# A change to a kernel

A Trainium2 kernel in raw Bass. Each change is traced through the code before it is run; then its result is given, and at the end why.

## The inputs

From the reference program:

~~~python
D_MODEL = 1024
BATCH = 1
SEQ = 512
DEPTH = 1
HEAD_DIM = 64
ATTN_HEADS = 8
ATTN_KV_HEADS = 2
ATTN_GROUP = ATTN_HEADS // ATTN_KV_HEADS
RET_HEADS = 8
ATTN_WIDTH = ATTN_HEADS * HEAD_DIM
KV_WIDTH = ATTN_KV_HEADS * HEAD_DIM
RET_WIDTH = RET_HEADS * HEAD_DIM
MIX_WIDTH = ATTN_WIDTH + RET_WIDTH
IN_PROJ = ATTN_WIDTH + 2 * KV_WIDTH + 4 * RET_WIDTH
WINDOW = 128
BLOCK = 128
RET_CHUNK = 128
ROPE_THETA = 10000.0
D_FF = -(-8 * D_MODEL // (3 * 256)) * 256
EPS = 1e-6
NEG_INF = -1e30
D_FF_2 = 2816
MLSTM_HEADS = 4
MLSTM_DQK = 128
MLSTM_DV = 256
MLSTM_CHUNK = 64
CONV_WIDTH = 4
FOX_HEADS = 16
FOX_DH = 64
FOX_BLOCK = 128
N_MOD = 9
MLSTM_QK = MLSTM_HEADS * MLSTM_DQK
MLSTM_V = MLSTM_HEADS * MLSTM_DV
FOX_W = FOX_HEADS * FOX_DH
MIX_SPLITS = (MLSTM_QK, MLSTM_QK, MLSTM_V, MLSTM_V, MLSTM_HEADS, MLSTM_HEADS, FOX_W, FOX_W, FOX_W, FOX_HEADS, D_MODEL, D_MODEL)
MIX_WIDTH_2 = 2 * MLSTM_QK + 2 * MLSTM_V + 2 * MLSTM_HEADS + 3 * FOX_W + FOX_HEADS + 2 * D_MODEL
def setup_inputs(seed=0):
    out = dict(first_inputs(seed))
    for name, value in second_inputs(seed + 1).items():
        if name != "x":
            out[name + "_2"] = value
    return out
def setup_inputs(seed=0):
    import zlib
    import numpy as np
    out = dict(_drawn_inputs(seed))
    spreads = {}
    factors = {'attn_norm_w': 2.814,
     'q_norm_w': 8.0,
     'k_norm_w': 8.0,
     'attn_sink': 8.0,
     'ret_norm_w': 6.735,
     'ffn_norm_w': 4.19,
     'b_ada_2': 4.579,
     'ffn1_norm_g_2': 8.0,
     'mix_norm_g_2': 8.0,
     'conv_b_2': 64.0,
     'mlstm_norm_g_2': 64.0,
     'fox_q_norm_g_2': 8.0,
     'fox_k_norm_g_2': 8.0,
     'ffn2_norm_g_2': 8.0,
     'conv_w_2': 8.0}
    for name, (base, spread) in spreads.items():
        noise = np.random.default_rng([zlib.crc32(name.encode()), seed]).standard_normal(out[name].shape)
        drawn = base * np.exp(spread * noise) if base else spread * noise
        out[name] = __import__('jax').numpy.asarray(drawn.astype(out[name].dtype))
    for name, factor in factors.items():
        out[name] = (out[name] * factor).astype(out[name].dtype)
    return out
~~~

## The kernel

This version passes the check below. Parts that the changes do not touch are left out, as marked.

~~~python
from contextlib import ExitStack
import numpy as np
import concourse.bass as bass
from concourse import mybir
F32 = mybir.dt.float32
F32R = mybir.dt.float32r
BF16 = mybir.dt.bfloat16
ALU = mybir.AluOpType
ACT = mybir.ActivationFunctionType
AX = mybir.AxisListType
P = 128
S = 512
D = 1024
KC = D // P
NB = S // P
DH = 64
# ... lines 17 to 19 left out
WC = KC * P
# ... lines 21 to 27 left out
DV = 256
# ... lines 29 to 35 left out
SLAB = {}
# ... lines 37 to 41 left out
    SLAB[_name], TILE[_name] = _n, _q
# ... lines 43 to 46 left out
for _name, _count in (("attn_norm", KC), ("ffn_norm", KC), ("ffn1_norm", KC), ("mix_norm", KC), ("ffn2_norm", KC),
# ... lines 48 to 50 left out
                      ("fox_q", FH // 2), ("fox_k", FH // 2), ("b_merge", 16), ("sel", MH), ("selp", FH // 2)):
# ... lines 52 to 54 left out
PRIMED = ("act_lo", "ada_acc", "evac0", "evac1", "f_qk", "m_conv", "m_nMd", "m_qk", "m_turned", "m_values",
          "m_weighted", "m_gated", "m_y", "mg", "mg_lo", "norm_sum", "probs_scaled", "rope_out", "row_split", "ssum",
          "w_lo", "x_lo", "y_lo", "yb_lo", "z_lo")
def build(nc, x_in, cols_in, const_in, rel_in, w_in, wd_in, ada_in, c_in, gates_in, out):
    ctx = ExitStack()
    with ctx:
        def sb(name, shape, dt=F32, scope=ctx):
            return scope.enter_context(nc.sbuf_tensor(name, shape, dt))
        sems = {}
        def sem(name):
            if name not in sems:
                sems[name] = ctx.enter_context(nc.semaphore(name))
            return sems[name]
        def primed(count):
            return count + 1
# ... lines 70 to 79 left out
        ident = sb("ident", [P, P])
        ones = sb("ones", [P, P])
        blk = sb("blk", [P, P])
        identb = sb("identb", [P, P], BF16)
        ge = sb("ge", [P, P])
        geb = sb("geb", [P, P], BF16)
        leb = sb("leb", [P, P], BF16)
        ssum = sb("ssum", [P, S])
        sqn = sb("sqn", [P, 2, S])
# ... lines 89 to 95 stand in the diff
        shs = sb("shs", [P, 3, KC, 2], F32R)
        fb = sb("fb", [P, 4])
        ffs = ExitStack()
        acth = sb("acth", [P, FC, S], F32R, ffs)
        actl = sb("actl", [P, FC, S], F32R, ffs)
        gsil = sb("gsil", [P, 2, S], F32, ffs)
        aprod = sb("aprod", [P, 2, S], F32, ffs)
        adaw = sb("adaw", [P, 2, D], F32, ffs)
        crow = sb("crow", [P, D], F32, ffs)
# ... lines 105 to 142 left out
        selp = sb("selp", [P, 2, P], F32R, mix)
        fsp = sb("fsp", [P, S], F32R, mix)
# ... lines 145 to 159 left out
        rden = sb("rden", [P, NB], F32, mls)
# ... lines 161 to 177 left out
        fox = ExitStack()
        fraw = sb("fraw", [P, 2, S], F32, fox)
        fsq = sb("fsq", [P, 2, S], F32, fox)
        frs = sb("frs", [P, 2, S], F32, fox)
        fq = sb("fq", [P, 2, S], F32, fox)
        fk = sb("fk", [P, 2, S], F32, fox)
        fvraw = sb("fvraw", [P, S], F32, fox)
        fv = sb("fv", [P, NB, P], F32, fox)
        fprob = sb("fprob", [P, 2, S], F32, fox)
        fpT = sb("fpT", [P, 2, S], F32, fox)
        ybh = sb("ybh", [P, KC, S], F32R, fox)
        ybl = sb("ybl", [P, KC, S], F32R, fox)
        fox.close()
# ... lines 191 to 195 left out
        mg = sb("mg", [P, 1, S], F32, mix)
        mix.close()
        bank = [ctx.enter_context(nc.psum_tensor(f"bank{i}", [P, S], F32)) for i in range(8)]
        proj = bank[0:2]
        def c1(name, i=0, rows=slice(0, P)):
            if isinstance(i, int):
                return col[rows, COL[name] + i:COL[name] + i + 1]
            return col[rows, bass.ds(i + COL[name], 1)]
# ... lines 204 to 211 stand in the diff
            return max(0, b - 1), min(NB - 1, b + 1)
        def halves(e):
            return slice(e * DH, e * DH + DH), slice(DH - e * DH, P - e * DH)
        def window(k):
            lo, hi = keys(k // 2)
            return (hi - lo + 1) * P
        SINK = 3 * P
        FIRST = {1: "ff0", 2: "ff1", 3: "mlstm", 4: "ff2"}
# ... lines 220 to 227 left out
        def _(sp):
# ... lines 229 to 236 left out
            def load_wide(i, per, n0, k):
                n = n0 - downs_before(n0) + k
                src = w_in[n] if i is None else w_in[bass.ds(i * per + n, 1)].rearrange("a p n -> (a p) n")
                load(n0 + k if i is None else i * per + (n0 + k), (n0 + k) % 2, src, WC)
# ... lines 241 to 253 left out
            def load_const(dst, at, n, name):
                sp.dma_start(dst[:], const_in[:, at:at + n]).then_inc(sem(name), 16)
# ... lines 256 to 308 left out
        def _(pool):
# ... lines 310 to 336 left out
            pool.wait_ge(sem("w_lo"), primed(SLAB["merge"] + 2))
# ... lines 338 to 342 left out
        def _(pe):
            def slab(n, s, b, uses, ih, il, chunks, first=True, last=True, ready=None, part=None):
                lo, hi = part or (0, len(chunks))
# ... lines 346 to 349 left out
                for j in range(lo, hi):
# ... lines 351 to 353 left out
                    W = slice(j * P, j * P + P)
                    for a, (w, v) in enumerate(((whi, ih), (whi, il), (wlo, ih))):
                        mm = nc.tensor.matmul(proj[b][:], w[:, s, W], v[:, k, :], start=first and j == 0 and a == 0,
# ... lines 357 to 359 left out
            def wide(name, i, per, s, ready=None, ih=xh, il=xl, part=None):
                slab(i * per + (SLAB[name] + s), s % 2, s % 2, i * (per // 2) + (TILE[name] + s) // 2, ih, il,
                     range(KC), ready=ready, part=part)
# ... lines 363 to 369 left out
            def unscaled(r, hi, lo, dst, at, j, done, rows=P):
                for k in range(KC):
# ... lines 372 to 383 left out
                    for a, (w, v) in enumerate(((hi, xh), (hi, xl), (lo, xh))):
                        mm = nc.tensor.matmul(dst, w(k), v[:, k, :], start=k == 0 and a == 0, stop=k == KC - 1 and a == 2,
# ... lines 386 to 401 left out
            def transpose_values(src, dst_bank, done):
                for b in range(NB):
                    tr = nc.tensor.transpose(dst_bank[:, b * P:(b + 1) * P], src[:, b * P:(b + 1) * P], ident[:])
                tr.then_inc(sem(done), 1)
            pe.wait_ge(sem("ones"), 1)
            def sums_and_turn(p):
# ... lines 408 to 411 left out
                for e in range(2):
                    H, O = halves(e)
# ... lines 414 to 423 left out
                    pe.wait_ge(sem("probs"), t * 8 + 2 * b)
# ... lines 425 to 441 left out
                    mm.then_inc(sem("scores"), 1)
            def win_turn(t, k):
                pe.wait_ge(sem("probs_scaled"), primed(t * 8 + (k + 1)))
                if k >= 2:
                    pe.wait_ge(sem("pT_copied"), t * 8 + (k - 1))
# ... lines 447 to 450 left out
                for j in range(window(k) // P):
                    tr = nc.tensor.transpose(bank[5 + k % 2][:, j * P:(j + 1) * P], prob[:, k % 2, j * P:(j + 1) * P], ident[:])
                tr.then_inc(sem("pT_ready"), 1)
            def win_values(t, b):
                lo, hi = keys(b)
                pe.wait_ge(sem("pT_copied"), t * 8 + (2 * b + 2))
# ... lines 457 to 461 left out
                for j in range(hi - lo + 1):
                    for e in range(2):
                        H = slice(e * DH, e * DH + DH)
                        mm = nc.tensor.matmul(bank[7][H, b * P:(b + 1) * P], vtok[:, lo + j, H], pT[:, e, j * P:(j + 1) * P],
                                              start=j == 0, stop=j == hi - lo, skip_group_check=True)
                mm.then_inc(sem("values"), 2)
# ... lines 468 to 471 left out
            def ret_keys_turn(t):
                pe.wait_ge(sem("rope_out"), primed(t * 2 + (QT + 2)))
                for b in range(NB):
                    tr = nc.tensor.transpose(bank[5][:, b * P:(b + 1) * P], rkf[:, b * P:(b + 1) * P], ident[:])
                tr.then_inc(sem("ret_kT"), 1)
            def ret_scores():
                for b in range(NB):
                    for e in range(2):
                        H, B = slice(e * DH, e * DH + DH), slice(b * P, (b + 1) * P)
                        mm = nc.tensor.matmul(bank[2 + e][:, B], rkf[H, B], rqf[H, B], start=True, stop=True, skip_group_check=True)
                        if b == NB - 1:
                            mm.then_inc(sem("ret_scores"), 1)
            def ret_states(t):
# ... lines 485 to 487 left out
                for e in range(2):
                    for b in range(NB):
                        mm = nc.tensor.matmul(kv[:, e, :, b], kz[:, b, e, :], rvtok[:, b, e * DH:e * DH + DH], start=True, stop=True,
                                              skip_group_check=True)
                mm.then_inc(sem("ret_kv"), 1)
            def ret_inner(t):
                pe.wait_ge(sem("ret_decayed"), t * 2 + 2)
                for b in range(NB):
                    for e in range(2):
                        H, B = slice(e * DH, e * DH + DH), slice(b * P, (b + 1) * P)
                        nc.tensor.matmul(bank[4][H, B], rvtok[:, b, H], prob[:, e, B], start=b == 0, stop=False, skip_group_check=True)
            def ret_cross(t):
# ... lines 500 to 502 left out
                for c in range(NB):
                    for e in range(2):
                        H, C = slice(e * DH, e * DH + DH), slice(c * P, (c + 1) * P)
                        at = 1 + e * NB * DH + c
                        mm = nc.tensor.matmul(bank[4][H, C], rst[:, at:at + NB * (DH - 1) + 1:NB], qx[:, e, C], start=False,
                                              stop=c == NB - 1, skip_group_check=True)
                mm.then_inc(sem("ret_values"), 1)
# ... lines 510 to 604 left out
            def mlstm_values(hd, b):
                pe.wait_ge(sem("m_weighted"), primed(hd * NB + (b + 1)))
                for c in range(b, NB):
                    mm = nc.tensor.matmul(bank[4 + c][:, 0:DV + 1], sT[:, b % 2, (c - b) * P:(c - b + 1) * P], mv[:, b, :],
                                          start=b == 0, stop=b == c, skip_group_check=True)
                mm.then_inc(sem("m_values"), 1)
            def mlstm_turn_back(hd):
                pe.wait_ge(sem("m_scaled"), hd * NB + NB)
                for j in range(2):
                    for c in range(NB):
                        tr = nc.tensor.transpose(bank[2 + j][:, c * P:(c + 1) * P], hm[:, c, j * P:(j + 1) * P], ident[:])
                    tr.then_inc(sem("m_back"), 1)
            def mlstm_head(hd, first=False):
                head = sel[:, bass.ds(hd, 1), :].rearrange("p a n -> p (a n)")
                for s in range(2, 5):
                    wide("mlstm", hd, 6, s)
# ... lines 621 to 624 left out
                wide("mlstm", hd, 6, 5, part=(0, KC // 2))
                if first:
                    pe.wait_ge(sem("frow"), 1)
                    for b in range(NB):
                        tr = nc.tensor.transpose(bank[6][:, b * 96:(b + 1) * 96], mf[:, b * P:(b + 1) * P], ident[0:96, 0:96])
                    tr.then_inc(sem("m_cols"), 1)
# ... lines 631 to 633 left out
                wide("mlstm", hd, 6, 5, part=(KC // 2, KC))
# ... lines 635 to 644 left out
                        mlstm_scores(hd, b + 2)
                wide("mlstm", hd, 6, 6)
                wide("mlstm", hd, 6, 7, part=(0, 6))
                mlstm_turn_back(hd)
                wide("mlstm", hd, 6, 7, part=(6, KC))
            slab(SLAB["mlstm"] + 1, 1, 1, (TILE["mlstm"] + 1) // 2, xh, xl, range(KC), ready=("x_lo", KC * 2))
            mlstm_head(0, first=True)
            with pe.Fori(0, MH - 1) as i:
                mlstm_head(i + 1)
# ... lines 654 to 691 stand in the diff
                for k in (s - 1, s):
                    pe.wait_ge(sem(f"evac{k % 2}"), primed(i * 3 + (TILE["fox"] + k) // 2 + 1))
            def fox_sums(s):
                for j, dst in enumerate((bank[4], proj[s % 2])):
                    for e in range(2):
                        O, R = halves(e) if j else (halves(e)[0],) * 2
                        nc.tensor.matmul(dst[O, :], blk[R, R], fsq[R, j, :], start=True, stop=True,
                                         skip_group_check=True).then_inc(sem("f_ss"), 1)
            def fox_turn_values(t, i, s):
                pe.wait_ge(sem(f"evac{s % 2}"), primed(i * 3 + (TILE["fox"] + s) // 2 + 1))
                transpose_values(fvraw, bank[4], "f_vT")
# ... lines 703 to 730 stand in the diff
                fox_values(t, NB - 1)
            wide("fox", 0, 6, 2, part=(0, 7))
            fox_squares(0, 1)
            fox_sums(1)
            wide("fox", 0, 6, 2, part=(7, KC))
            pe.wait_ge(sem("f_ln"), 1)
            wide("fox", 0, 6, 3, part=(0, 4))
# ... lines 738 to 743 stand in the diff
                    fox_pair(i, tt)
            fox_pair(FH // 4 - 1, 0)
            fox_pair(FH // 4 - 1, 1, more=False)
            wide("merge", 0, 4, 3, ih=ybh, il=ybl, ready=("yb_lo", 0))
            with pe.Fori(0, KC - 1) as m:
                wide("merge", m, 4, 4)
                wide("merge", m, 4, 5, ih=yah, il=yal)
                wide("merge", m, 4, 6)
                wide("merge", m, 4, 7, ih=ybh, il=ybl)
            with pe.Fori(0, N_OUT // 2) as i:
                for s in range(2):
                    wide("out2", i, 2, s, ih=mgh, il=mgl, ready=("mg_lo", 0))
# ... lines 756 to 758 left out
        def _(act):
            def split(i, per, n0, k, width):
                s = (n0 + k) % 2
                act.wait_ge(sem(f"raw_in{s}"), i * (8 * per) + ((n0 + k) // 2 * 16 + 16))
                if not isinstance(i, int) or i * per + n0 + k >= 2:
                    act.wait_ge(sem("mm_done"), i * per + (n0 + k - 1))
                nc.scalar.activation(whi[:, s, 0:width], raw[:, s, 0:width], ACT.Copy).then_inc(sem("w_hi"), 1)
            def width(name):
                return DC if name.startswith("down") else WC
            def steps(name, per, count, body, after=None, i0=0):
                def ahead_in(i, last):
                    def ahead(k):
                        if last and k >= per - 2:
                            if after:
                                split(0, 2, SLAB[after], k - (per - 2), width(after))
                        else:
                            split(i, per, SLAB[name] + i0 * per + 2, k, width(name))
# ... lines 776 to 785 left out
            def inverse_root(name, i, src, dst, width):
                nc.scalar.activation(dst, src, ACT.Ln, scale=1.0 / width, bias=epsc[:]).then_inc(sem(name + "_ln"), 1)
                act.wait_ge(sem(name + "_ln"), i + 1)
                nc.scalar.activation(dst, dst, ACT.Exp, scale=-0.5).then_inc(sem(name + "_rstd"), 1)
            def z_high(r, m, weight):
                nc.scalar.activation(chunk(xh, m), chunk(h, m), ACT.Identity, scale=weight(m)).then_inc(sem("z_hi"), 1)
            def norm(r, shift=None, splits={}):
                act.wait_ge(sem("norm_sum"), primed(r + 1))
                inverse_root("norm", r, bank[6][:], rstd[:], D)
                for c in range(KC):
# ... lines 796 to 800 left out
                    if shift is None:
                        nc.scalar.activation(xh[:, c, :], tmp[c % 3], ACT.Copy).then_inc(sem("x_hi"), 1)
                        continue
                    sh = modc[:, shift * KC + c:shift * KC + c + 1]
                    nc.scalar.activation(xh[:, c, :], tmp[c % 3], ACT.Identity, bias=sh).then_inc(sem("x_hi"), 1)
# ... lines 806 to 818 left out
            def first_norm():
                act.wait_ge(sem("norm_sum"), primed(1))
                nc.scalar.activation(ssum[:], bank[4][:], ACT.Copy).then_inc(sem("sumx"), 1)
                inverse_root("norm", 0, bank[4][:], rstd[:], D)
            def rope_tile(p):
                matmuls(p + 1)
                act.wait_ge(sem("rope_out"), primed(max(p - 1, 0)))
                for e in range(2):
                    H, O = halves(e)
# ... lines 828 to 831 left out
            def rope_roots(p):
                act.wait_ge(sem("rope_var"), p + 1)
                nc.scalar.activation(rr[:], rr[:], ACT.Ln, scale=1.0 / DH, bias=eps2[:]).then_inc(sem("rope_ln"), 1)
                act.wait_ge(sem("rope_ln"), p + 1)
                nc.scalar.activation(rr[:], rr[:], ACT.Exp, scale=-0.5).then_inc(sem("rope_rstd"), 1)
            def win_exps(t, k):
                e = k % 2
                act.wait_ge(sem("negmax"), t * 8 + (k + 1))
                if k >= 2:
                    act.wait_ge(sem("pT_ready"), t * 8 + (k - 1))
                st = stat[:, e, :]
                W = window(k)
                nc.scalar.activation(prob[:, e, 0:W + 1], bank[2 + e][:, SINK - W:SINK + 1], ACT.Exp, bias=st[:, 1:2],
                                     accum_out=st[:, 2:3]).then_inc(sem("probs"), 1)
            def win_copy(t, k):
                act.wait_ge(sem("pT_ready"), t * 8 + (k + 1))
                if k >= 2:
                    act.wait_ge(sem("values"), t * 8 + (k - 1))
                nc.scalar.activation(pT[:, k % 2, 0:window(k)], bank[5 + k % 2][:, 0:window(k)],
                                     ACT.Copy).then_inc(sem("pT_copied"), 1)
            def ret_bands(t):
                act.wait_ge(sem("decay_log"), t * 4 + 4)
                nc.scalar.activation(band[:], band[:], ACT.Exp).then_inc(sem("decay"), 1)
            def ret_query_decays(t):
                for d in range(2):
                    at = (t * 2 + d) * P
                    nc.scalar.activation(xi[:, at:at + P], rel[:, (2 + d) * P:(3 + d) * P], ACT.Exp,
                                         scale=lgp[:, d * 4 + t:d * 4 + t + 1]).then_inc(sem("ret_consts"), 1)
            def ret_key_decays():
                for d in range(2):
                    H = slice(d * DH, d * DH + DH)
                    nc.scalar.activation(zeta[:, d * RH:(d + 1) * RH], lg[:, d * RH:(d + 1) * RH], ACT.Exp,
                                         scale=rel[:, 4 * P + d:4 * P + d + 1]).then_inc(sem("ret_consts"), 1)
                    nc.scalar.activation(gam[H, :], lg[H, d * RH:(d + 1) * RH], ACT.Exp, scale=float(P)).then_inc(sem("ret_consts"), 1)
# ... lines 866 to 868 left out
            def mixing_step(t, more=True, tail=True):
# ... lines 870 to 883 left out
                act.wait_ge(sem("values"), t * 8 + 8)
                nc.scalar.activation(chunk(yh, t * 2), bank[7][:], ACT.Copy).then_inc(sem("y_hi"), 1)
                split(t, 4, n, 4, WC)
                act.wait_ge(sem("vT"), t + 2)
                nc.scalar.activation(rvtok[:].rearrange("p b n -> p (b n)"), bank[4][:], ACT.Copy).then_inc(sem("vtok"), 1)
# ... lines 889 to 958 left out
            def ff_first(run):
# ... lines 960 to 971 left out
                nc.scalar.activation(chunk(acth, 0), aprod[:, 0, :], ACT.Copy).then_inc(sem("act_hi"), 1)
# ... lines 973 to 976 left out
                nc.scalar.activation(chunk(acth, 1), aprod[:, 1, :], ACT.Copy).then_inc(sem("act_hi"), 1)
# ... lines 978 to 998 left out
            nc.scalar.activation(zg[:], zt[:], ACT.Identity, bias=fb[0:96, 2:3]).then_inc(sem("gates_out"), 1)
            nc.scalar.activation(zi[:], zt[64:64 + MH, :], ACT.Identity, bias=fb[64:64 + MH, 2:3]).then_inc(sem("gates_out"), 1)
            def conv_tile(hd, j, i, s):
                matmuls(i * 6 + (SLAB["mlstm"] + s + 1))
                act.wait_ge(sem("m_conv"), primed(hd * 2))
                nc.scalar.activation(qz[:, j, CONV - 1:], proj[j][:], ACT.Identity,
                                     bias=c1("b_mlstm", i * 6 + s)).then_inc(sem(f"evac{j}"), 1)
                split(i, 6, SLAB["mlstm"], s + 2, WC)
            def mlstm_weight(hd, b):
# ... lines 1008 to 1011 left out
                nc.scalar.activation(Dm[:, b % 2, 0:P], nMd[:, b * P:(b + 1) * P], ACT.Exp, bias=a).then_inc(sem("m_D"), 1)
            def mlstm_head(hd, more=True, first=False):
                n = SLAB["mlstm"]
                for j in range(2):
                    matmuls(hd * 6 + (n + j + 3))
                    act.wait_ge(sem("m_turned"), primed(hd * 2))
                    nc.scalar.activation(mvT[:, j, :], proj[j][:], ACT.Identity,
                                         bias=c1("b_mlstm", hd * 6 + (j + 2))).then_inc(sem(f"evac{j}"), 1)
                    split(hd, 6, n, j + 4, WC)
                if first:
                    act.wait_ge(sem("rows_clear"), 2)
                    act.wait_ge(sem("row_split"), primed(3))
                    for j in range(3):
                        nc.scalar.activation(msM[32 * j:32 * j + MH, :], gsp[0:MH, j, :], ACT.Copy).then_inc(sem("m_rows"), 1)
# ... lines 1026 to 1033 left out
                nc.scalar.activation(so[:, 0, :], proj[0][:], ACT.Identity,
                                     bias=c1("b_mlstm", hd * 6 + 4)).then_inc(sem("evac0"), 1)
                if not first:
                    split(hd, 6, n, 6, WC)
                for j in range(2):
                    act.wait_ge(sem("m_turned"), primed(hd * 2 + (j + 1)))
                    nc.scalar.activation(mv[:, :, j * P:(j + 1) * P], bank[2 + j][:].rearrange("p (b n) -> p b n", b=NB),
                                         ACT.Copy).then_inc(sem("m_v"), 1)
                if first:
                    act.wait_ge(sem("m_cols"), 1)
                    cols = bank[6][:, 0:NB * 96].rearrange("p (b n) -> p b n", b=NB)
                    nc.scalar.activation(acol[:].rearrange("p (b n) -> p b n", b=NB), cols[:, :, 64:64 + MH],
                                         ACT.Copy).then_inc(sem("m_acols"), 1)
# ... lines 1047 to 1050 left out
                nc.scalar.activation(nM[:], bank[4][:], ACT.Copy).then_inc(sem("m_nM"), 1)
# ... lines 1052 to 1058 left out
                nc.scalar.activation(so[:, 1, :], proj[1][:], ACT.Identity,
                                     bias=c1("b_mlstm", hd * 6 + 5)).then_inc(sem("evac1"), 1)
# ... lines 1061 to 1070 left out
                for c in range(NB):
                    spent = Dm[:, c // 2, c % 2 * DV:c % 2 * DV + DV]
                    nc.scalar.activation(spent, bank[4 + c][:, 0:DV], ACT.Square, scale=rden[:, c:c + 1],
# ... lines 1074 to 1076 left out
                if more:
                    conv_tile(hd + 1, 0, hd, 6)
                else:
                    fox_tile(0, 0, 0, 0)
                if more:
                    conv_tile(hd + 1, 1, hd, 7)
                else:
                    fox_tile(0, 0, 1, 1)
                for j in range(2):
                    act.wait_ge(sem("m_gated"), primed(hd * 2 + (j + 1)))
                    nc.scalar.activation(chunk(yah, hd * 2 + j), hn[:, j, :], ACT.Copy).then_inc(sem("m_yhi"), 1)
            def fox_tile(p, i, s, j, later=False):
                matmuls(i * 6 + (SLAB["fox"] + s + 1))
                act.wait_ge(sem("f_qk"), primed(p * 2))
                bias = c1("b_fox", i * 6 + s)
                if j:
                    for e in range(2):
                        H, O = halves(e)
                        nc.scalar.activation(fsq[O, 1, :], proj[s % 2][H, :], ACT.Square, bias=c1("b_fox", i * 6 + s, rows=H))
                else:
                    nc.scalar.activation(fsq[:, 0, :], proj[s % 2][:], ACT.Square, bias=bias)
                nc.scalar.activation(fraw[:, j, :], proj[s % 2][:], ACT.Identity, bias=bias).then_inc(sem(f"evac{s % 2}"), 1)
                if not later:
                    split(i, 6, SLAB["fox"], s + 2, WC)
            act.wait_ge(sem("pads"), 1)
            conv_tile(0, 1, 0, 1)
            act.wait_ge(sem("g_abs"), 1)
            nc.scalar.activation(zt[0:48, :], zt[0:48, :], ACT.Exp, scale=-1.0).then_inc(sem("g_exp"), 1)
            act.wait_ge(sem("g_exp"), 1)
            nc.scalar.activation(zt[0:48, :], zt[0:48, :], ACT.Ln, bias=ones[0:48, 0:1]).then_inc(sem("g_ln"), 1)
            mlstm_head(0, first=True)
            with act.Fori(0, MH - 2) as i:
                mlstm_head(i + 1)
# ... lines 1110 to 1121 stand in the diff
                act.wait_ge(sem("values"), t * 8 + (UA + k - 1))
                nc.scalar.activation(fpT[:, k % 2, 0:W], bank[5 + k % 2][:, 0:W], ACT.Copy).then_inc(sem("pT_copied"), 1)
            def fox_values(i, s):
                matmuls(i * 6 + (SLAB["fox"] + s + 1))
                nc.scalar.activation(fvraw[:], proj[s % 2][:], ACT.Identity,
                                     bias=c1("b_fox", i * 6 + s)).then_inc(sem(f"evac{s % 2}"), 1)
            def fox_log(p, s, j):
                act.wait_ge(sem("f_ss"), p * 4 + 4)
                nc.scalar.activation(frs[:, j, :], (bank[4], proj[s % 2])[j][:], ACT.Ln, scale=1.0 / DH,
                                     bias=epsc[:]).then_inc(sem("f_ln"), 1)
            def fox_root(p, j):
                act.wait_ge(sem("f_ln"), p * 2 + (2 - j))
                nc.scalar.activation(frs[:, j, :], frs[:, j, :], ACT.Exp, scale=-0.5).then_inc(sem("f_rstd"), 1)
            def merge_tile(j):
                matmuls(SLAB["merge"] + j + 1)
                if j == 1:
                    nc.scalar.activation(br[:, 0, :], proj[1][:], ACT.Copy).then_inc(sem("evac1"), 1)
# ... lines 1139 to 1186 stand in the diff
            fox_pair(FH // 4 - 1, 0)
            fox_pair(FH // 4 - 1, 1, more=False)
            def merge_high(m):
                act.wait_ge(sem("mg"), primed(m + 1))
                nc.scalar.activation(chunk(mgh, m), mg[:, 0, :], ACT.Copy).then_inc(sem("mg_hi"), 1)
            def merge_step(i, ahead):
                n = SLAB["merge"] + 4
                for j in range(2):
                    matmuls(i * 4 + (n + 2 * j + 1))
                    act.wait_ge(sem("evac1"), primed(i * 2 + (TILE["merge"] // 2 + j + 1)))
                    nc.scalar.activation(sg[:, j, :], proj[0][:], ACT.Sigmoid,
                                         bias=c1("b_merge", i * 2 + (j + 2))).then_inc(sem("evac0"), 1)
# ... lines 1199 to 1202 left out
            act.wait_ge(sem("evac0"), primed(TILE["merge"] // 2 + 2))
            for j in range(2):
                nc.scalar.activation(sg[:, j, :], sg[:, j, :], ACT.Sigmoid).then_inc(sem("mg_sig"), 1)
            matmuls(SLAB["merge"] + 4)
            split(0, 4, SLAB["merge"], 5, WC)
            merge_high(0)
            steps("merge", 4, KC - 1, merge_step, "out2", i0=1)
# ... lines 1210 to 1215 left out
        def _(dve):
# ... lines 1217 to 1219 left out
            def weight_low(i, per, n0, k):
                n = n0 + k
                dve.wait_ge(sem("w_lo"), primed(i * per + n))
                dve.wait_ge(sem("w_hi"), i * per + (n + 1))
                V.tensor_tensor(wlo[:, n % 2, 0:WC], raw[:, n % 2, 0:WC], whi[:, n % 2, 0:WC].bitcast(F32),
                                ALU.subtract).then_inc(sem("w_lo"), 1)
# ... lines 1226 to 1272 left out
            for e in range(2):
                H = slice(e * DH, e * DH + DH)
# ... lines 1275 to 1286 left out
            V.tensor_tensor(wlo[:, 1, 0:WC], raw[:, 1, 0:WC], whi[:, 1, 0:WC].bitcast(F32), ALU.subtract).then_inc(sem("w_lo"), 1)
# ... lines 1288 to 1299 left out
            def const_casts():
# ... lines 1301 to 1303 left out
                V.tensor_copy(leb[:], leconst[:]).then_inc(sem("const_ready"), 1)
# ... lines 1305 to 1333 left out
            def ret_turn_queries(t):
                dve.wait_ge(sem("rope_out"), primed(t * 2 + QT))
                dve.wait_ge(sem("evac0"), primed(t * 2 + (TILE["ret"] // 2 + 1)))
                for q in range(4):
                    R, O = slice(q * 32, q * 32 + 32), slice((q ^ 1) * 32, (q ^ 1) * 32 + 32)
# ... lines 1339 to 1356 left out
            def ret_queries(t):
                dve.wait_ge(sem("rope_out"), primed(t * 2 + (QT + 1)))
                for e in range(2):
                    H = slice(e * DH, e * DH + DH)
                    for d in range(2):
                        at = xi[:, bass.ds(t * (2 * P) + d * P, P)][H].unsqueeze(1).to_broadcast([DH, NB - 1, P])
                        C = slice((1 - d) * P, (NB - d) * P)
# ... lines 1364 to 1376 left out
            def ret_scans(t):
# ... lines 1378 to 1380 left out
                F, B = slice(0, DH), slice(DH, P)
# ... lines 1382 to 1387 left out
            def maxima(u, k, width, at=0):
                st = stat[:, k % 2, :]
                dve.wait_ge(sem("scores"), u + (k + 1))
                if not isinstance(u, int) or u + k > 0:
                    dve.wait_ge(sem("probs_scaled"), primed(u + (k - 1)))
                V.tensor_reduce(st[:, 0:1], bank[2 + k % 2][:, at:at + width], AX.X, ALU.max).then_inc(sem("rowmax"), 1)
                dve.wait_ge(sem("rowmax"), u + (k + 1))
                V.tensor_scalar(st[:, 1:2], st[:, 0:1], -1.0, None, ALU.mult).then_inc(sem("negmax"), 1)
# ... lines 1396 to 1401 left out
                dve.wait_ge(sem("probs"), t * 8 + (k + 1))
                V.reciprocal(st[:, 5:6], st[:, 2:3]).then_inc(sem("rden"), 1)
                dve.wait_ge(sem("rden"), t * 8 + (k + 1))
                V.tensor_scalar(prob[:, k % 2, 0:W], prob[:, k % 2, 0:W], st[:, 5:6], None,
                                ALU.mult).then_inc(sem("probs_scaled"), 1)
# ... lines 1407 to 1553 left out
            def ada_part(i, r0, s):
                dve.wait_ge(sem(f"ada_in{s % 2}"), i * 32 + ((r0 + s) // 2 * 16 + 16))
                W = adaw[:, s % 2, :]
# ... lines 1557 to 1569 left out
            def modulations(r0, r1, v0, v1):
                at = slice(3 * r0 * KC, 3 * r1 * KC)
# ... lines 1572 to 1681 left out
            def mlstm_head(hd, more=True):
# ... lines 1683 to 1686 left out
                for b in range(NB):
                    W = S - b * P
# ... lines 1689 to 1698 left out
                V.scalar_tensor_tensor(rden[:], den[:], -1.0, den[:], ALU.mult, ALU.max).then_inc(sem("m_den"), 1)
                dve.wait_ge(sem("m_den"), hd * (NB + 3) + (NB + 1))
                V.tensor_tensor(den[:], rden[:], emmc[:, bass.ds(hd * NB, NB)], ALU.max).then_inc(sem("m_den"), 1)
                dve.wait_ge(sem("m_den"), hd * (NB + 3) + (NB + 2))
                V.reciprocal(rden[:], den[:]).then_inc(sem("m_rden"), 1)
                dve.wait_ge(sem("m_rden"), hd + 1)
                dve.wait_ge(sem("m_rstd"), hd + 1)
                V.tensor_tensor(hsc[:], hrs[:], rden[:], ALU.mult).then_inc(sem("m_den"), 1)
# ... lines 1707 to 1709 left out
                if more:
# ... lines 1711 to 1717 left out
                if more:
# ... lines 1719 to 1723 left out
            convolve(0, 1)
            fg = cs[32:48, :]
            V.tensor_copy(fsp[32:48, :], fg).then_inc(sem("f_rows"), 1)
            V.tensor_copy(fsp[96:112, :], fg).then_inc(sem("f_rows"), 1)
            dve.wait_ge(sem("f_rows"), 1)
            for at in (0, 64):
                V.tensor_tensor(fsp[at:at + 16, :], fg, fsp[32:48, :].bitcast(F32), ALU.subtract).then_inc(sem("f_rows"), 1)
            with dve.Fori(0, MH - 1) as hd:
                mlstm_head(hd)
# ... lines 1733 to 1746 stand in the diff
                V.scalar_tensor_tensor((fq, fk)[j][:, par, :], fraw[:, j, :], c1(("fox_q", "fox_k")[j], p), frs[:, j, :], ALU.mult,
                                       ALU.mult).then_inc(sem("f_qk"), 1)
            def fox_selector(p, par):
                V.tensor_scalar(selp[:, par, :], ones[:], c1("selp", p), None, ALU.mult).then_inc(sem("f_sel"), 1)
# ... lines 1751 to 1786 stand in the diff
                    fox_pair(i, tt)
            fox_pair(FH // 4 - 1, 0)
            fox_pair(FH // 4 - 1, 1, more=False)
            def branch(m, j):
                matmuls(m * 4 + (SLAB["merge"] + 2 * j + 2))
                dve.wait_ge(sem("mg"), primed(m))
                dve.wait_ge(sem("evac0"), primed(m * 2 + (TILE["merge"] // 2 + j + 1)))
                V.tensor_tensor(br[:, j, :], proj[1][:], sg[:, j, :], ALU.mult).then_inc(sem("evac1"), 1)
            def merged(m):
                dve.wait_ge(sem("evac1"), primed(m * 2 + (TILE["merge"] // 2 + 2)))
# ... lines 1797 to 1800 left out
            dve.wait_ge(sem("evac1"), primed(TILE["merge"] // 2 + 1))
# ... lines 1802 to 1814 left out
def constants():
    p = np.arange(P)
    ident = np.eye(P, dtype=np.float32)
# ... lines 1818 to 1839 left out
def kernel(**inputs):
# ... lines 1841 to 1866 left out
    merge = [t for m in range(KC) for t in (gates[m], wa[m], gates[KC + m], wb[m])]
# ... lines 1868 to 1877 left out
    for at, c in gate_rows:
# ... lines 1879 to 1908 left out
~~~

## The check

Each version is built for the chip and then run in the instruction-level simulator with its race detector on. The run must end, and the outputs must be finite and agree with the reference within bounds. A version can fail by a data race, a semaphore race, a deadlock, NaN or inf, wrong values, a read of memory that it has not written, or a refusal by the build. The simulator fills memory that was never written with NaN and refuses most reads of bytes that still belong to an earlier tile.

## Change 1, to the kernel above

~~~diff
--- before.py
+++ after.py
@@ -89,7 +89,7 @@
         rstd = sb("rstd", [P, S])
         tmp = (sqn[:, 0, :], sqn[:, 1, :], ssum[:])
         gates_raw = sb("gates_raw", [P, KC * 96])
-        stat = sb("stat", [P, 2, 8])
+        stat = sb("stat", [P, 4, 8])
         lg = sb("lg", [P, 2 * RH])
         epsc = sb("epsc", [P, 1])
         eps2 = sb("eps2", [P, 1])
@@ -204,8 +204,12 @@
         def chunk(t, m):
             flat = t[:].rearrange("p c s -> p (c s)") if len(t.shape) == 3 else t
             return flat[:, m * S:m * S + S] if isinstance(m, int) else flat[:, bass.ds(m * S, S)]
-        BESIDE = (((0, 0, 6),), ((0, 6, 8), (1, 0, 5)), ((1, 5, 8), (2, 0, 3)), ((2, 3, 8),))
-        LAST_BESIDE = (((1, 0, 5),), ((1, 5, 8), (2, 0, 2)), ((2, 2, 6),), ((2, 6, 8),))
+        LAST_BESIDE = {1: ((1, 0, 7),), 2: ((1, 7, 8), (2, 0, 5)), 3: ((2, 5, 8),)}
+        SHORT = (0, 2, 1, 3)
+        def place(k):
+            return k if k > 3 else SHORT.index(k)
+        def block_at(b):
+            return slice(P, 3 * P) if b == 1 else slice(0, (b + 1) * P)
         RET_BESIDE = (((0, 0, 8),), ((1, 0, 6),), ((1, 6, 8), (2, 0, 4)), ((2, 4, 8),))
         QT = 1 + AH // 2
         def keys(b):
@@ -654,38 +658,42 @@
             UA = AH * NB
             def fox_scores(t, tt, b, beside=lambda: None):
                 W = (b + 1) * P
-                pe.wait_ge(sem("probs"), t * 8 + (UA + 2 * b))
+                C = block_at(b)
+                pe.wait_ge(sem("probs"), t * 8 + (UA + (2 * b if b > 1 else 0)))
                 if b == 0:
                     pe.wait_ge(sem("f_qk"), primed(t * 2 + 2))
                     pe.wait_ge(sem("f_sel"), t + 1)
                 for e in range(2):
                     H = slice(e * DH, e * DH + DH)
-                    nc.tensor.matmul(bank[2 + e][:, 0:W], fq[H, tt, b * P:W], fk[H, tt, 0:W], start=True, stop=False,
+                    nc.tensor.matmul(bank[2 + e][:, C], fq[H, tt, b * P:W], fk[H, tt, 0:W], start=True, stop=False,
                                      skip_group_check=True)
                 for e in range(2):
                     H = slice(e * DH, e * DH + DH)
-                    nc.tensor.matmul(bank[2 + e][:, 0:W], selp[H, tt, :], fsp[H, 0:W], start=False, stop=False,
+                    nc.tensor.matmul(bank[2 + e][:, C], selp[H, tt, :], fsp[H, 0:W], start=False, stop=False,
                                      skip_group_check=True)
                 beside()
                 for e in range(2):
-                    nc.tensor.matmul(bank[2 + e][:, W - P:W], identb[:], leb[:], start=False, stop=True,
+                    nc.tensor.matmul(bank[2 + e][:, C.stop - P:C.stop], identb[:], leb[:], start=False, stop=True,
                                      skip_group_check=True).then_inc(sem("scores"), 1)
             def fox_turn(t, k):
                 b = k // 2
-                pe.wait_ge(sem("probs_scaled"), primed(t * 8 + (UA + k + 1)))
-                pe.wait_ge(sem("pT_copied"), t * 8 + (UA + k - 1))
+                at = block_at(b).start
+                pe.wait_ge(sem("probs_scaled"), primed(t * 8 + (UA + place(k) + 1)))
+                pe.wait_ge(sem("pT_copied"), t * 8 + (UA + (k - 1 if b > 1 else 0)))
                 for j in range(b + 1):
-                    tr = nc.tensor.transpose(bank[5 + k % 2][:, j * P:(j + 1) * P], fprob[:, k % 2, j * P:(j + 1) * P], ident[:])
+                    C = slice(at + j * P, at + (j + 1) * P)
+                    tr = nc.tensor.transpose(bank[5 + k % 2][:, C], fprob[:, k % 2, C], ident[:])
                 tr.then_inc(sem("pT_ready"), 1)
             def fox_values(t, b):
-                pe.wait_ge(sem("pT_copied"), t * 8 + (UA + 2 * b + 2))
+                at = block_at(b).start
+                pe.wait_ge(sem("pT_copied"), t * 8 + (UA + max(4, 2 * b + 2)))
                 if b == 0:
                     pe.wait_ge(sem("f_v"), t + 1)
                     pe.wait_ge(sem("yb_lo"), primed(t))
                 for j in range(b + 1):
                     for e in range(2):
                         H = slice(e * DH, e * DH + DH)
-                        mm = nc.tensor.matmul(bank[7][H, b * P:(b + 1) * P], fv[:, j, H], fpT[:, e, j * P:(j + 1) * P],
+                        mm = nc.tensor.matmul(bank[7][H, b * P:(b + 1) * P], fv[:, j, H], fpT[:, e, at + j * P:at + (j + 1) * P],
                                               start=j == 0, stop=j == b, skip_group_check=True)
                 mm.then_inc(sem("values"), 2)
             def fox_squares(i, s):
@@ -703,28 +711,30 @@
             def fox_pair(i, tt, more=True):
                 t = i * 2 + tt
                 s = 3 * tt + 4
-                for b in range(NB):
-                    fox_turn(t, 2 * b)
-                    fox_turn(t, 2 * b + 1)
-                    if b == 0:
+                for b in range(1, NB):
+                    for k in SHORT if b == 1 else (2 * b, 2 * b + 1):
+                        fox_turn(t, k)
+                    if b == 1:
                         fox_turn_values(t, i, s - 2)
-                        fox_scores(t, tt, 1)
-                    elif b + 1 < NB:
-                        if more and b == 2:
+                        fox_scores(t, tt, 2)
+                    elif b == 2:
+                        if more:
                             fox_squares(i, s)
-                        fox_scores(t, tt, b + 1, beside=lambda: fox_values(t, b - 1))
+                        fox_scores(t, tt, 3, beside=lambda: (fox_values(t, 0), fox_values(t, 1)))
+                        if more:
+                            fox_sums(s)
                     else:
-                        fox_values(t, NB - 2)
+                        fox_values(t, 2)
                         if more:
                             fox_scores(t + 1, 1 - tt, 0)
-                    if more and b == 2:
-                        fox_sums(s)
-                    for j, lo, hi in BESIDE[b] if more else LAST_BESIDE[b]:
-                        if more:
-                            if (j, lo) == (2, 0):
-                                pe.wait_ge(sem("f_ln"), t * 2 + 3)
-                            wide("fox", i, 6, s + j, part=(lo, hi))
-                        elif j == 1:
+                            fox_scores(t + 1, 1 - tt, 1)
+                    if more:
+                        if b == 3:
+                            pe.wait_ge(sem("f_ln"), t * 2 + 3)
+                        wide("fox", i, 6, s + b - 1)
+                        continue
+                    for j, lo, hi in LAST_BESIDE[b]:
+                        if j == 1:
                             wide("merge", 0, 4, 1, ih=yah, il=yal, ready=("m_y", 0), part=(lo, hi))
                         else:
                             wide("merge", 0, 4, 2, part=(lo, hi))
@@ -738,6 +748,7 @@
             pe.wait_ge(sem("f_rows"), 4)
             pe.wait_ge(sem("m_gated"), primed(MH * 2))
             fox_scores(0, 0, 0)
+            fox_scores(0, 0, 1)
             wide("fox", 0, 6, 3, part=(4, KC))
             with pe.Fori(0, FH // 4 - 1) as i:
                 for tt in range(2):
@@ -1110,12 +1121,16 @@
             mlstm_head(MH - 1, more=False)
             UA = AH * NB
             def fox_exps(t, k):
-                W = (k // 2 + 1) * P
-                act.wait_ge(sem("negmax"), t * 8 + (UA + k + 1))
-                act.wait_ge(sem("pT_ready"), t * 8 + (UA + k - 1))
-                st = stat[:, k % 2, :]
-                nc.scalar.activation(fprob[:, k % 2, 0:W], bank[2 + k % 2][:, 0:W], ACT.Exp, bias=st[:, 1:2],
+                C = block_at(k // 2)
+                act.wait_ge(sem("negmax"), t * 8 + (UA + (k + 1 if k > 3 else 2 + k % 2 * 2)))
+                act.wait_ge(sem("pT_ready"), t * 8 + (UA + (k - 1 if k > 3 else 0)))
+                st = stat[:, k if k < 4 else k % 2, :]
+                nc.scalar.activation(fprob[:, k % 2, C], bank[2 + k % 2][:, C], ACT.Exp, bias=st[:, 1:2],
                                      accum_out=st[:, 2:3]).then_inc(sem("probs"), 1)
+            def fox_copy_two(t, e):
+                act.wait_ge(sem("pT_ready"), t * 8 + (UA + 2 * e + 2))
+                act.wait_ge(sem("values"), t * 8 + UA)
+                nc.scalar.activation(fpT[:, e, 0:3 * P], bank[5 + e][:, 0:3 * P], ACT.Copy).then_inc(sem("pT_copied"), 2)
             def fox_copy(t, k):
                 W = (k // 2 + 1) * P
                 act.wait_ge(sem("pT_ready"), t * 8 + (UA + k + 1))
@@ -1139,48 +1154,54 @@
                 else:
                     nc.scalar.activation(sg[:, j // 2, :], proj[0][:], ACT.Identity,
                                          bias=c1("b_merge", j // 2)).then_inc(sem("evac0"), 1)
-                if j > 0:
-                    split(0, 4, SLAB["merge"], j + 2, WC)
+                split(0, 4, SLAB["merge"], j + 2, WC)
             def fox_pair(i, tt, more=True):
                 t = i * 2 + tt
                 s = 3 * tt + 4
-                for b in range(NB):
-                    fox_copy(t, 2 * b)
-                    fox_copy(t, 2 * b + 1)
-                    if b == 0:
-                        act.wait_ge(sem("f_vT"), t + 1)
-                        nc.scalar.activation(fv[:].rearrange("p b n -> p (b n)"), bank[4][:], ACT.Copy).then_inc(sem("f_v"), 1)
-                    if b + 1 < NB:
-                        fox_exps(t, 2 * b + 2)
-                        if more and b == 2:
-                            fox_log(t + 1, s, 1)
-                        fox_exps(t, 2 * b + 3)
-                    if more and b < 2:
-                        fox_tile(t + 1, i, s - 1 + b, b, later=b == 0)
-                    if more and b == 2:
-                        fox_log(t + 1, s, 0)
-                        fox_root(t + 1, 1)
-                        fox_root(t + 1, 0)
-                        split(i, 6, SLAB["fox"], s + 3, WC)
-                        fox_values(i, s + 1)
-                    if not more and b != 2:
-                        merge_tile((0, 1, 1, 2)[b])
+                for e in range(2):
+                    fox_copy_two(t, e)
+                act.wait_ge(sem("f_vT"), t + 1)
+                nc.scalar.activation(fv[:].rearrange("p b n -> p (b n)"), bank[4][:], ACT.Copy).then_inc(sem("f_v"), 1)
                 if more:
-                    fox_exps(t + 1, 0)
-                    fox_exps(t + 1, 1)
+                    fox_tile(t + 1, i, s - 1, 0, later=True)
+                else:
+                    merge_tile(0)
+                for k in (4, 5):
+                    fox_exps(t, k)
+                if more:
+                    split(i, 6, SLAB["fox"], s + 1, WC)
+                    fox_tile(t + 1, i, s, 1)
+                else:
+                    merge_tile(1)
+                for k in (4, 5):
+                    fox_copy(t, k)
+                fox_exps(t, 6)
+                if more:
+                    fox_log(t + 1, s, 1)
+                fox_exps(t, 7)
+                if more:
+                    fox_log(t + 1, s, 0)
+                    fox_root(t + 1, 1)
+                    fox_root(t + 1, 0)
+                    split(i, 6, SLAB["fox"], s + 3, WC)
+                    fox_values(i, s + 1)
+                for k in (6, 7):
+                    fox_copy(t, k)
+                if more:
+                    for k in SHORT:
+                        fox_exps(t + 1, k)
+                else:
+                    merge_tile(2)
                 act.wait_ge(sem("values"), t * 8 + (UA + 8))
                 nc.scalar.activation(chunk(ybh, t), bank[7][:], ACT.Copy).then_inc(sem("yb_hi"), 1)
-                if more:
-                    split(i, 6, SLAB["fox"], s + 4, WC)
             for j in (1, 0):
                 fox_log(0, 1, j)
             for j in (1, 0):
                 fox_root(0, j)
             fox_values(0, 2)
             split(0, 6, SLAB["fox"], 4, WC)
-            fox_exps(0, 0)
-            fox_exps(0, 1)
-            split(0, 6, SLAB["fox"], 5, WC)
+            for k in SHORT:
+                fox_exps(0, k)
             with act.Fori(0, FH // 4 - 1) as i:
                 for tt in range(2):
                     fox_pair(i, tt)
@@ -1733,14 +1754,19 @@
             mlstm_head(MH - 1, more=False)
             UA = AH * NB
             def fox_maxima(t, k):
-                maxima(t * 8 + UA, k, (k // 2 + 1) * P)
+                st = stat[:, k if k < 4 else k % 2, :]
+                dve.wait_ge(sem("scores"), t * 8 + (UA + (k + 1 if k > 3 else 4)))
+                dve.wait_ge(sem("probs_scaled"), primed(t * 8 + (UA + (k - 1 if k > 3 else 0))))
+                V.tensor_reduce(st[:, 0:1], bank[2 + k % 2][:, block_at(k // 2)], AX.X, ALU.max).then_inc(sem("rowmax"), 1)
+                dve.wait_ge(sem("rowmax"), t * 8 + (UA + place(k) + 1))
+                V.tensor_scalar(st[:, 1:2], st[:, 0:1], -1.0, None, ALU.mult).then_inc(sem("negmax"), 1)
             def fox_scale(t, k):
-                st = stat[:, k % 2, :]
-                W = (k // 2 + 1) * P
-                dve.wait_ge(sem("probs"), t * 8 + (UA + k + 1))
+                st = stat[:, k if k < 4 else k % 2, :]
+                C = block_at(k // 2)
+                dve.wait_ge(sem("probs"), t * 8 + (UA + place(k) + 1))
                 V.reciprocal(st[:, 5:6], st[:, 2:3]).then_inc(sem("rden"), 1)
-                dve.wait_ge(sem("rden"), t * 8 + (UA + k + 1))
-                V.tensor_scalar(fprob[:, k % 2, 0:W], fprob[:, k % 2, 0:W], st[:, 5:6], None,
+                dve.wait_ge(sem("rden"), t * 8 + (UA + place(k) + 1))
+                V.tensor_scalar(fprob[:, k % 2, C], fprob[:, k % 2, C], st[:, 5:6], None,
                                 ALU.mult).then_inc(sem("probs_scaled"), 1)
             def fox_normed(p, par, j):
                 dve.wait_ge(sem("f_rstd"), p * 2 + (2 - j))
@@ -1751,36 +1777,37 @@
             def fox_pair(i, tt, more=True):
                 t = i * 2 + tt
                 s = SLAB["fox"] + 3 * tt + 4
-                for b in range(NB):
-                    if b > 0:
-                        fox_scale(t, 2 * b)
-                        fox_scale(t, 2 * b + 1)
-                    if more and b == 2:
-                        weight_low(i, 6, s, 2)
-                        fox_selector(t + 1, 1 - tt)
-                    if b + 1 < NB:
-                        fox_maxima(t, 2 * b + 2)
-                        fox_maxima(t, 2 * b + 3)
-                    if more and b == 0:
-                        weight_low(i, 6, s, 1)
+                for k in (4, 5):
+                    fox_maxima(t, k)
+                for k in (4, 5):
+                    fox_scale(t, k)
+                if more:
+                    weight_low(i, 6, s, 1)
+                    fox_selector(t + 1, 1 - tt)
+                for k in (6, 7):
+                    fox_maxima(t, k)
+                if more:
+                    weight_low(i, 6, s, 2)
+                for k in (6, 7):
+                    fox_scale(t, k)
                 if more:
                     for j in (1, 0):
                         fox_normed(t + 1, 1 - tt, j)
                     weight_low(i, 6, s, 3)
-                    fox_maxima(t + 1, 0)
-                    fox_maxima(t + 1, 1)
-                    fox_scale(t + 1, 0)
-                    fox_scale(t + 1, 1)
+                    for k in SHORT:
+                        fox_maxima(t + 1, k)
+                    for k in SHORT:
+                        fox_scale(t + 1, k)
                 dve.wait_ge(sem("yb_hi"), t + 1)
                 V.tensor_tensor(chunk(ybl, t), bank[7][:], chunk(ybh, t).bitcast(F32), ALU.subtract).then_inc(sem("yb_lo"), 1)
             dve.wait_ge(sem("q_scale"), 2)
             fox_selector(0, 0)
             for j in (1, 0):
                 fox_normed(0, 0, j)
-            for k in range(2):
+            for k in SHORT:
                 fox_maxima(0, k)
             weight_low(0, 6, SLAB["fox"], 4)
-            for k in range(2):
+            for k in SHORT:
                 fox_scale(0, k)
             with dve.Fori(0, FH // 4 - 1) as i:
                 for tt in range(2):
~~~

### Trace

1. The hunks in order.
   - `stat` grows from 2 to 4 slots, 64 bytes more per partition.
   - `BESIDE` goes. `LAST_BESIDE` is rewritten; `SHORT`, `place` and `block_at` are new.
   - PE: `fox_scores`, `fox_turn` and `fox_values` use the columns of `block_at` in banks 2, 3, 5 and 6, and `fpT`. Waits on `probs`, `pT_copied` and `probs_scaled` change.
   - PE `fox_pair` starts at b=1 and issues whole slabs. The prologue adds `fox_scores(0, 0, 1)`.
   - ACT: `fox_exps` changes, `fox_copy_two` is new with an increment of 2, `merge_tile(0)` now splits, `fox_pair` is reordered, and the prologue loses `split(..., 5)`.
   - DVE: `fox_maxima` and `fox_scale` change slots and waits, and the pair is reordered.

2. Layout. `block_at(0)` is 0:128, `block_at(1)` 128:384, `block_at(2)` 0:384, `block_at(3)` 0:512. For b=1, `fk[H, tt, 0:W]` has 256 columns, which matches C. The mask lands at 256:384, the diagonal block. For b=0 it lands at 0:128. Can b=1's `start=True` damage b=0 in the same bank? It clears bits over the whole bank (the Trainium skill's PSUM page), but not data. All three b=0 matmuls per bank are issued earlier, and matmuls complete in program order. No later matmul adds to 0:128 before b=2 starts it afresh, so b=0 survives.

3. Scores against readers. Each b adds 2 to `scores`: 2, 4, 6, 8. `fox_maxima` for k≤3 waits for 4, so DVE does not read banks 2 or 3 while b=1 is being written. k=4 waits for 5 (bank 2's last matmul) and k=5 for 6. b=2 waits for `probs` UA+4, all four short exps. b=3 waits for UA+6. For t+1, b=0 and b=1 wait for (t+1)*8+UA, all eight exps of t. Each exp follows its own DVE reduction through `negmax`, so DVE has left the bank too.

4. DVE against ACT in one bank. DVE runs maxima 0, 2, 1, 3. `fox_exps` waits for `negmax` 2 for k=0 and 2, and 4 for k=1 and 3. At 2, both reads of bank 2 are over and DVE is in bank 3; at 4 all are over. k=4 waits for 5 while DVE reads bank 3 for k=5. No collision.

5. Counters under `place`: 0→0, 2→1, 1→2, 3→3. Maxima, exps, scales and turns all run in `SHORT` order. `rowmax`, `probs`, `rden` and `probs_scaled` waits of `place(k) + 1` therefore name the right instruction, including DVE's own read-after-write on `stat`.

6. Slots of `stat`: k≤3 uses 0..3, later k uses k%2. Maxima 4 waits for `probs_scaled` UA+3, meaning 0, 2 and 1 are scaled, so slot 0 is free. Maxima 5 waits for 4. 6 and 7 wait for 5 and 6. The next t waits for all 8. Scale 0 writes `fprob[0, 0:128]` while exp 2 may write 128:384; these are disjoint.

7. `fprob`, bank 5 and `fpT`. Turns 0, 2, 1, 3 raise `pT_ready` to 1..4. Copy e=0 waits for 2 (both writes of bank 5), e=1 for 4. Exp 4 waits for 3, so turns 0 and 2 are over, and exp 5 for 4. `pT_copied` steps 2, 4, 5, 6, 7, 8. Turn 4's wait of 3 is met only at 4, and turns 5, 6, 7 wait for 4, 5, 6. `values` steps 2, 4, 6, 8. Copy 4's wait of 3 is met only at 4, after both short value products have read `fpT`. Copy 6's wait of 5 is met at 6. Can `fox_copy_two` overwrite the previous pair's values input? It waits for `values` at t*8+UA, all of t-1. At t=0, UA=32 equals four window steps of 8. The copied 0:384 was wholly written by the turns.

8. Bank 7: `fox_values(t, 0)` waits for `yb_lo` primed(t) and for `f_v`; `fox_values(t, 1)` follows it on PE. Its `start` clears bits of column block 0, whose group is already complete. Block 2 waits for `pT_copied` 6 and block 3 for 8.

9. Slab numbering. The ACT prologue now ends at split 4. Pair s=4 splits s+1, s+2 (inside `fox_tile`) and s+3: 5, 6, 7. Pair s=7 gives 8, 9, 10, and the next i starts at 6+5=11. DVE `weight_low` gives 5, 6, 7 likewise. At i=3, tt=0, slabs 5, 6, 7 are fox 23, merge 0 and merge 1. The last pair's `merge_tile(0)`, `(1)` and `(2)` split merge 2, 3 and 4, and the unchanged tail splits 5. No slab is missing or doubled. Low parts from merge 2 follow Pool's `primed(SLAB["merge"] + 2)` wait; the lines after it are left out.

10. Projection banks, s=4. `wide(4)` writes `proj[0]` after slab 2's evacuation. `fox_squares` waits for the tiles of 3 and 4, then `fox_sums` writes bank 4 and `proj[0]`. ACT's read of bank 4 for `fv` is closed by the `f_v` wait in values 0, issued just before. `wide(5)` uses `proj[1]`. `wide(6)` reuses `proj[0]` and first waits for `f_ln` t*2+3, which is the j=1 log that reads it. The next `fox_turn_values` writes bank 4 after the j=0 log: `fox_scores(t+1, ..., 0)` waited for `f_qk`, which follows both roots.

11. Does the steady pair deadlock? ACT: copies, `fv`, tile 3, exps 4 and 5 (need scores 2), split 5, tile 4 (needs `wide(4)`, whose low part is from the previous pair), copies 4 and 5. PE reaches values 0/1 after turns 4/5, tile 4 and `probs` 6, all before ACT's copy 4. Then ACT does exp 6, the logs, exp 7, the roots, and split 7, which needs `wide(5)`. That needs DVE's low 5, which DVE does after scale 4/5. DVE's low 6 needs only split 6. Then PE does turns 6/7, values 2 and scores t+1 after `f_qk`. DVE's low 7 follows split 7, then maxima t+1. PE's `wide(6)` precedes values 3, and its low 6 is already done. ACT's exps t+1 need `negmax` only, then `values` 8. No cycle.

12. Last pair, t=7. `merge_tile(0)` needs merge 0, issued by pair 6's last `wide`. PE merge 1 runs (0,7), then (7,8) after scores 3. Scores 3 needs exps 4/5, which ACT does before `merge_tile(1)`. Merge 2 (0,5) needs split 2, done in `merge_tile(0)`, and the evacuation of merge 0. Turns 6/7 need ACT's copies 4/5 and exps 6/7, which come after `merge_tile(1)`, already satisfiable. `merge_tile(2)` needs merge 2's (5,8), after values 2, whose copies 4/5 come earlier. Values 3 follows. It ends. Where `sg` and `br` lie is left out.

13. Prologue. PE's second score call has only the `probs` UA wait of its own; `f_qk` and `f_sel` are waited for at b=0. DVE maxima SHORT, then low 4 after split 4, then scales. ACT does split 4 before its exps, and split 4 needs slab 2, already issued. `fox_tile(1, 0, 3, 0)` needs slab 3's second half, issued after the scores with no dependence on the exps. It closes.

14. Parity buffers. `fox_selector(t+1)` overwrites `selp[1-tt]` after maxima 5 of t, which implies that all scores of t-1 are complete. `fq` and `fk` are written later still. The new operands are ordinary ones: 3P columns within one bank, and VectorE with one PSUM input.

15. Weighing: no fault is found. The riskiest new access is copy 4 over `fpT[:, 0, 0:384]`, closed by `values` at `UA + k - 1` with steps of 2. What remains is 64 bytes of SBUF, whose total cannot be formed, and the unseen Pool and sync lines. The forecast is a pass.

Verdict before the run: it passes the check (chance of passing: 88 in 100).

### Result

The version passed the check. It also gave the right result on a Trainium2 chip.

## Why change 1 passed

A near version failed with a data race:

~~~text
PsumBankConflict: PSUM bank conflict (core 0): DVE READ(bank2) and the earlier Activation READ(bank2) both use PSUM bank 2, partitions 0-31, and nothing orders them: the earlier instruction is Activation instruction #626 and engine DVE is only synchronized with Activation instructions through #623.
Prior Instruction I-6543 : ACT Activation wait:S[pT_ready]>=32 out=[dt.float32@fprob_set:[[1024, 128], [1, 128]], dt.float32@stat_set+2:[[32, 128], [1, 1]]] in=[dt.float32@bank2_set:[[512, 128], [1, 128]], dt.float32@stat_set+1:[[32, 128], [1, 1]], 1, 0] func=ActivationFunctionType.Exp  update:S[probs]++1
[cut]
~~~

From that version to this one (the hunks that bear on the fault; 6 others are left out):

~~~diff
--- before.py
+++ after.py
@@ -206,4 +206,7 @@
             return flat[:, m * S:m * S + S] if isinstance(m, int) else flat[:, bass.ds(m * S, S)]
         LAST_BESIDE = {1: ((1, 0, 7),), 2: ((1, 7, 8), (2, 0, 5)), 3: ((2, 5, 8),)}
+        SHORT = (0, 2, 1, 3)
+        def place(k):
+            return k if k > 3 else SHORT.index(k)
         def block_at(b):
             return slice(P, 3 * P) if b == 1 else slice(0, (b + 1) * P)
@@ -1123,5 +1123,5 @@
             def fox_exps(t, k):
                 C = block_at(k // 2)
-                act.wait_ge(sem("negmax"), t * 8 + (UA + k + 1))
+                act.wait_ge(sem("negmax"), t * 8 + (UA + (k + 1 if k > 3 else 2 + k % 2 * 2)))
                 act.wait_ge(sem("pT_ready"), t * 8 + (UA + (k - 1 if k > 3 else 0)))
                 st = stat[:, k if k < 4 else k % 2, :]
@@ -1795,7 +1795,7 @@
                         fox_normed(t + 1, 1 - tt, j)
                     weight_low(i, 6, s, 3)
-                    for k in range(4):
+                    for k in SHORT:
                         fox_maxima(t + 1, k)
-                    for k in range(4):
+                    for k in SHORT:
                         fox_scale(t + 1, k)
                 dve.wait_ge(sem("yb_hi"), t + 1)
@@ -1805,8 +1805,8 @@
             for j in (1, 0):
                 fox_normed(0, 0, j)
-            for k in range(4):
+            for k in SHORT:
                 fox_maxima(0, k)
             weight_low(0, 6, SLAB["fox"], 4)
-            for k in range(4):
+            for k in SHORT:
                 fox_scale(0, k)
             with dve.Fori(0, FH // 4 - 1) as i:
~~~

The likeliest place to break was bank 2 or 3 in the short blocks. Two score blocks now share each bank, and ACT's exps and DVE's reductions both read it. The protection is `act.wait_ge(sem("negmax"), t * 8 + (UA + (k + 1 if k > 3 else 2 + k % 2 * 2)))` together with DVE's order `SHORT = (0, 2, 1, 3)`. After two `negmax` increments, both reductions of bank 2 (k=0, 2) are over. After four, those of bank 3 are over too.

The near version ran its maxima in `range(4)`, and `fox_exps` waited for `UA + k + 1`. Exp 0 could therefore start after one increment, while the reduction for k=2 still had bank 2 to read. The message fits: the ACT Exp with `wait:S[pT_ready]>=32` is t=0 with UA=32, and its 128 columns of `bank2_set` are k=0. The DVE read is likely k=2's `tensor_reduce`.

The columns are disjoint (0:128 against 128:384), which does not help. The rule comes from both the message and the Trainium skill's PSUM page: two engines may not access one bank in one quadrant at once, reads against reads included. This version also ran correctly on the chip.

The trace in hindsight. The forecast was right. Step 4 decided it, with the exact `negmax` counts 2 and 4. Two details in step 11 are false, neither touching the verdict. "exp 6, the logs, exp 7, the roots": the code runs `fox_exps(t, 6)`, the j=1 log, `fox_exps(t, 7)`, then the j=0 log and the roots. "DVE's low 6 needs only split 6": it also stands behind `fox_maxima` 6 and 7 on DVE's queue, which wait for `scores` UA+7 and UA+8; there is still no cycle. Step 15 ranked copy 4 as riskiest, whereas the near failure lay in step 4's place. Steps 9, 12 and 15 leaned on left-out lines (Pool, `sg`/`br`, sync and the SBUF total); the pass settles those doubts for this run.

To carry over. When a change puts two independent blocks into one PSUM bank, count for each reader whether its semaphore value covers the other engine's reads of every block in that bank, even at disjoint columns, and check that the issue order makes that count mean it.
